# A change to a kernel

A Trainium2 kernel in raw Bass. Each change is traced through the code before it is run; then its result is given, and at the end why.

## The inputs

From the reference program:

~~~python
D_MODEL = 1024
BATCH = 1
SEQ = 128
DEPTH = 2
DEC_BATCH = 1
DEC_SEQ = 2048
PAST_LEN = 128
GRID_W = 64
D_MIX = D_MODEL
BRANCH_W = D_MIX // 4
Q_BLOCK = 128
ROPE_THETA = 10000.0
EPS = 1e-6
MLA_V = 64
MLA_HEADS = BRANCH_W // MLA_V
MLA_NOPE = 64
MLA_ROPE = 32
MLA_QK = MLA_NOPE + MLA_ROPE
MLA_Q_RANK = 192
MLA_KV_RANK = 128
MLA_W = MLA_HEADS * MLA_V
SSD_P = 64
SSD_HEADS = BRANCH_W // SSD_P
SSD_W = SSD_HEADS * SSD_P
SSD_GROUPS = 2
SSD_N = 64
SSD_CONV = 3
SSD_CHUNK = 128
SSD_CONV_CH = SSD_W + 2 * SSD_GROUPS * SSD_N
CF_W = BRANCH_W
CF_K = 31
GQA_HD = 64
GQA_HEADS = BRANCH_W // GQA_HD
GQA_KV_HEADS = 2
GQA_W = GQA_HEADS * GQA_HD
SPLITS = (MLA_Q_RANK, MLA_KV_RANK, MLA_ROPE, MLA_W,
          SSD_CONV_CH, 2 * SSD_HEADS, SSD_W,
          CF_W, CF_W, CF_W,
          GQA_W, GQA_KV_HEADS * GQA_HD, GQA_KV_HEADS * GQA_HD, GQA_W)
IN_W = sum(SPLITS)
kernel_name = 'hybrid_diffusion_mla_ssd_conformer_gqa'
~~~

The reference program's inputs, by name, type and shape:

~~~text
x_prompt: float32 [1, 128, 1024]
x_sample: float32 [1, 2048, 1024]
cache_mla_ckv: float32 [1, 2, 128, 128]
cache_mla_krope: float32 [1, 2, 128, 32]
cache_gqa_k: float32 [1, 2, 128, 2, 64]
cache_gqa_v: float32 [1, 2, 128, 2, 64]
state_ssd: float32 [1, 2, 2, 4, 64, 64]
c: float32 [1, 1024]
c_ctx: float32 [1024]
w_mod: float32 [2, 1024, 3072]
b_mod: float32 [2, 3072]
norm_g: float32 [2, 1024]
w_in: float32 [2, 1024, 2920]
w_out: float32 [2, 1024, 1024]
mla_q_norm_g: float32 [2, 192]
mla_w_uq: float32 [2, 192, 384]
mla_kv_norm_g: float32 [2, 128]
mla_w_ukv: float32 [2, 128, 512]
mla_q_head_g: float32 [2, 96]
mla_k_head_g: float32 [2, 96]
ssd_conv_w: float32 [2, 3, 512]
ssd_conv_b: float32 [2, 512]
ssd_dt_bias: float32 [2, 2, 4]
ssd_a_log: float32 [2, 2, 4]
ssd_d: float32 [2, 4]
ssd_norm_g: float32 [2, 256]
cf_conv_w: float32 [2, 31, 256]
cf_conv_b: float32 [2, 256]
cf_ln_g: float32 [2, 256]
cf_ln_b: float32 [2, 256]
gqa_q_g: float32 [2, 64]
gqa_k_g: float32 [2, 64]
~~~

## The kernel

This version passes the check below. Parts that the changes do not touch are left out, as marked.

~~~python
from contextlib import ExitStack
import numpy as np
import concourse.bass as bass
from concourse import mybir
F32 = mybir.dt.float32
F32R = mybir.dt.float32r
I32 = mybir.dt.int32
ALU = mybir.AluOpType
ACT = mybir.ActivationFunctionType
AX = mybir.AxisListType
P = 128
D = 1024
DC = D // P
DEPTH = 2
LAT = 2048
NLAT = LAT // P
# ... lines 17 to 25 left out
D_Q, D_K, D_V, D_G = 2152, 2408, 2536, 2664
IN_W = 2920
# ... lines 28 to 33 stand in the diff
        quarter = dim // 4
        inv = np.float32(THETA) ** (-np.arange(quarter, dtype=np.float32) / np.float32(quarter))
        row = np.repeat(np.arange(LAT // GRID_W), GRID_W).astype(np.float32)
        col = np.tile(np.arange(GRID_W), LAT // GRID_W).astype(np.float32)
# ... lines 38 to 47 left out
START = 1
class Chain:
    def __init__(self, eng, sem, per=0, n=0):
        self.eng, self.sem, self.base, self.per, self.k = eng, sem, n * per if per else 0, per, 0
    def __call__(self, ins):
        self.k += 1
        ins.then_inc(self.sem, 1)
        self.eng.wait_ge(self.sem, self.base + self.k + START)
    def go(self, ins):
        self.k += 1
        ins.then_inc(self.sem, 1)
    def settle(self):
        self.eng.wait_ge(self.sem, self.base + self.k + START)
    def tile(self, n):
        assert self.k in (0, self.per), (self.sem, self.k)
        self.base, self.k = n * self.per, 0
    def end(self):
        assert self.k in (0, self.per), (self.sem, self.k)
# ... lines 66 to 71 left out
def emit(ins, sem, eng, value):
    ins.then_inc(sem, 1)
    eng.wait_ge(sem, value + START)
def rsqrt_steps(dve, step, y, v, t):
    step(dve.tensor_scalar(y.bitcast(I32), v.bitcast(I32), -0.5, 1597463007.0, ALU.mult, ALU.add))
    for _ in range(3):
# ... lines 78 to 83 left out
class Scope:
    def __init__(self, nc, x, tag):
        self.nc, self.x, self.tag, self.sems = nc, x, tag, []
    def sb(self, name, shape, dt=F32):
        return self.x.enter_context(self.nc.sbuf_tensor(f"{self.tag}_{name}", shape, dt))
    def ps(self, name, shape):
        return self.x.enter_context(self.nc.psum_tensor(f"{self.tag}_{name}", shape, F32))
    def sem(self, name):
        self.sems.append(self.x.enter_context(self.nc.semaphore(f"{self.tag}_{name}")))
        return self.sems[-1]
    def start(self):
        for sem in self.sems:
            self.nc.gpsimd.sem_clear(sem)
            self.nc.gpsimd.sem_inc(sem, START)
        self.nc.all_engine_barrier()
    def block(self):
        self.start()
        return self.x.enter_context(self.nc.Block())
# ... lines 102 to 120 left out
def modulation_phase(nc, A, K, S, W):
    RING, NB = 4, 6
    with ExitStack() as x:
# ... lines 124 to 129 left out
        rows = s.sb("rows", [HD + 2, DEPTH, NB // 2, 512])
        ng = s.sb("ng", [P, DEPTH, DC])
# ... lines 132 to 136 left out
        small, cond, tanhed, silued, rowed, turned, kept, spread, gated, dch = (
            s.sem(n) for n in ("small", "cond", "tanhed", "silued", "rowed", "turned", "kept", "spread", "gated", "dch"))
        loaded = [s.sem(f"loaded{i}") for i in range(RING)]
# ... lines 140 to 146 left out
        def _(sp):
            def load(i):
                sp.dma_start(w[i % RING][:, :], A["w_mod"][i // DC, (i % DC) * P:(i % DC + 1) * P, :]).then_inc(loaded[i % RING], 16)
            with nc.allow_non_contiguous_dma(reason="small vectors, channels on partitions"):
# ... lines 151 to 154 left out
                for l in range(DEPTH):
                    sp.dma_start(ng[:, l, :], A["norm_g"][l].rearrange("(c p) -> p c", p=P)).then_inc(small, 16)
                    for h, (p0, p1) in enumerate(halves_):
                        src = A["b_mod"][l].rearrange("(i h n) -> i h n", h=2, n=512)[:, h, :]
# ... lines 159 to 177 left out
        def _(pe):
            pe.wait_ge(silued, 1 + START)
            for i in range(DEPTH * DC):
                l, c = divmod(i, DC)
                pe.wait_ge(loaded[i % RING], 16 * (i // RING + 1) + START)
                for blk in range(NB):
                    p0, p1 = halves_[blk % 2]
# ... lines 185 to 187 left out
            for l in range(DEPTH):
# ... lines 189 to 191 left out
                for m in range(2 * DC):
                    blk, at = divmod(m * P, 512)
                    p0, p1 = halves_[blk % 2]
# ... lines 195 to 209 left out
        def _(dve):
# ... lines 211 to 217 left out
            for l in range(DEPTH):
                dve.wait_ge(used, DC * (l + 1) + START)
                for p0, p1 in halves_:
                    for i in range(NB // 2):
                        ins = dve.tensor_tensor(rows[p0:p1, l, i, :], pm[l][i][p0:p1, :], bias[p0:p1, l, i, :], ALU.add)
# ... lines 223 to 225 left out
            for l in range(DEPTH):
                dve.wait_ge(turned, l + 1 + START)
                for k in range(2):
                    for h in range(2):
                        c, src = slice(4 * h, 4 * h + 4), turned_at(l, h)
                        step(dve.tensor_copy(K.mod[:, l, k, DC + 4 * h:DC + 4 * h + 4], src[:, c, k]))
                        ins = dve.scalar_tensor_tensor(K.mod[:, l, k, c], src[:, DC + 4 * h:DC + 4 * h + 4, k], 1.0, ng[:, l, c],
# ... lines 233 to 246 left out
def load_weight_rows(sp, A, l, parts, c, raw, loaded):
    at = 0
    for first, width in parts:
        sp.dma_start(raw[:, at:at + width], A["w_in"][l][c * P:(c + 1) * P, first:first + width]).then_inc(loaded, 16)
        at += width
class InputWeights:
    def __init__(self, nc, x, l):
        self.s = Scope(nc, x, f"w_in{l}")
        self.raw = [self.s.sb(f"raw{i}", [P, D]) for i in range(4)]
        self.loaded = [self.s.sem(f"loaded{i}") for i in range(4)]
        self.s.start()
    def load_first(self, sp, A, l):
        for c in range(4):
            load_weight_rows(sp, A, l, CHANNELS, c, self.raw[c], self.loaded[c])
    def add_parts(self, second):
# ... lines 262 to 267 stand in the diff
    act.activation(hi[:, c, 0:width], raw[:, 0:width], ACT.Copy).then_inc(done, 1)
def split_low(dve, hi, lo, raw, c, width, done):
    dve.tensor_tensor(lo[:, c, 0:width], raw[:, 0:width], hi[:, c, 0:width].bitcast(F32), ALU.subtract).then_inc(done, 1)
def channels_phase(nc, A, K, S, l, xin, W):
    hi, lo, hi_next, lo_next = W.hi[0], W.lo[0], W.hi[1], W.lo[1]
    with ExitStack() as x:
# ... lines 274 to 284 left out
        pT = s.ps("pT", [P, D])
# ... lines 286 to 357 left out
        def _(pe):
# ... lines 359 to 373 left out
            for g in range(NGRP + 1):
# ... lines 375 to 378 left out
                for i in range(4):
# ... lines 380 to 382 left out
                    for f in range(2):
                        cols = slice((2 * i + f) * P, (2 * i + f + 1) * P)
                        for c in range(DC):
                            if g == 0 and i == 0 and f == 0:
                                pe.wait_ge(q["w_lo"], c + 1 + START)
                            H, L = hh[g % 2][:, 0:n, c, :], hl[g % 2][:, 0:n, c, :]
# ... lines 389 to 396 left out
        def _(act):
            def square(m):
                act.wait_ge(q[f"x_loaded{m % 2}"], 16 * (m // 2 + 1) + START)
                if m >= 2:
                    act.wait_ge(q["lo_ready"], m - 1 + START)
                if m:
                    act.wait_ge(q["r_ready"], m + START)
                act.activation(hf[m % 2][:, :], xt[m % 2][:, :], ACT.Square, accum_out=pss[:, :]).then_inc(q["ss_ready"], 1)
# ... lines 405 to 455 left out
            for g in range(NGRP + 1):
                first = 2 * g + 2
# ... lines 458 to 481 left out
        def _(dve):
            setup = Chain(dve, q["setup"])
# ... lines 484 to 498 left out
            def low(m):
                g, u = divmod(m, 2)
                dve.wait_ge(q["hi_ready"], m + 1 + START)
                flat = [t[g % 2][:, u, :, :].rearrange("p c t -> p (c t)") for t in (hl, hh)]
                dve.tensor_tensor(flat[0], hf[m % 2][:, :], flat[1].bitcast(F32), ALU.subtract).then_inc(q["lo_ready"], 1)
# ... lines 504 to 509 left out
            def conv_x(g):
# ... lines 511 to 521 left out
                for k in (0, 2):
                    for f in range(4):
# ... lines 524 to 526 left out
                        ins = dve.scalar_tensor_tensor(XY[:, f, 0:w_], X[:, f, k:k + w_], cw[:, f, k:k + 1], XY[:, f, 0:w_],
# ... lines 528 to 549 left out
            for g in range(NGRP + 1):
                first = 2 * g + 2
# ... lines 552 to 570 left out
def gates_phase(nc, A, K, S, l, W):
    hi, lo, hi_next, lo_next = W.hi[1], W.lo[1], W.hi[0], W.lo[0]
# ... lines 573 to 575 left out
    with ExitStack() as x:
# ... lines 577 to 653 left out
        def _(dve):
# ... lines 655 to 658 left out
            def tap(i, k):
# ... lines 660 to 662 left out
                for f in range(2):
# ... lines 664 to 670 left out
                    ins = dve.scalar_tensor_tensor(y, win[i][:, f, k:k + WIN], fw[:, f, k:k + 1], y, ALU.mult, ALU.add)
# ... lines 672 to 693 left out
def heads_phase(nc, A, K, S, l, W):
    hi, lo = W.hi[0], W.lo[0]
    NE = A_G + NDT
    with ExitStack() as x:
# ... lines 698 to 738 left out
        def _(sp):
# ... lines 740 to 751 left out
            for n in range(NT + 2):
                if n < NT:
                    rows = slice(n * P, (n + 1) * P)
# ... lines 755 to 767 left out
                if n >= 2:
# ... lines 769 to 777 left out
                    for o in range(2):
                        part = slice(o * HD, (o + 1) * HD)
# ... lines 780 to 805 left out
        def _(pe):
            def project(n, out, a, e):
                for c in range(DC):
                    H, L = ht[n % 2][:, 0, c, :], ht[n % 2][:, 1, c, :]
# ... lines 810 to 847 left out
        def _(act):
            def square(out, src, n, total):
                return act.activation(out, src, ACT.Square, scale=float(n) ** -0.5, accum_out=total)
# ... lines 851 to 888 left out
        def _(dve):
            setup = Chain(dve, q["gains"])
# ... lines 891 to 917 left out
            def heads(m):
                def rows(a, b_, w_):
# ... lines 920 to 946 left out
            def lows(m):
                dve.wait_ge(q["qst_ready"], m + 1 + START)
                dve.tensor_tensor(QST[:, 1, :, :], bQ[0:QK, :].rearrange("p (h t) -> p h t", h=4), QST[:, 0, :, :].bitcast(F32),
                                  ALU.subtract).then_inc(q["qlow_ready"], 1)
                dve.wait_ge(q["kst_ready"], m + 1 + START)
                dve.tensor_tensor(KST[:, 1, :, :], bR[0:QK, :].rearrange("p (h t) -> p h t", h=4), KST[:, 0, :, :].bitcast(F32),
                                  ALU.subtract).then_inc(q["klow_ready"], 1)
                dve.wait_ge(q["gst_ready"], m + 1 + START)
                dve.tensor_tensor(GST[:, :, 1, :], bG[:, 0:3 * P].rearrange("p (k t) -> p k t", k=3), GST[:, :, 0, :].bitcast(F32),
                                  ALU.subtract).then_inc(q["glow_ready"], 1)
            for n in range(NT + 2):
# ... lines 958 to 961 left out
                if 1 <= n <= NT:
# ... lines 963 to 969 stand in the diff
    NR = 3
    BACK = [CTX] + list(range(NLAT - 1, -1, -1))
    FWD = [CTX] + list(range(NLAT))
    PIECES = [(1537, NT * P + 2), (1025, 1537), (513, 1025), (1, 513)]
    with ExitStack() as x:
# ... lines 975 to 979 left out
        xd = s.sb("xd", [P, NT, W4])
# ... lines 981 to 988 stand in the diff
        T = s.sb("T", [P, 2, 4, HD])
# ... lines 990 to 1024 left out
        def diagonal(ap, h):
            rows = slice(h // 2 * HD, h // 2 * HD + HD)
            return ap[rows, h * HD:(h + 1) * HD]
        @block.sync
        def _(sp):
# ... lines 1030 to 1075 left out
            sp.wait_ge(q["c_stored"], 80 + START)
        @block.gpsimd
        def _(pool):
            zero = Chain(pool, q["zeroed"])
            zero(pool.memset(si[:, :, :, :], 0.0))
# ... lines 1081 to 1086 stand in the diff
                n = BACK[i]
                pe.wait_ge(q[f"x_loaded{piece(n)}"], 16 + START)
# ... lines 1089 to 1100 left out
            def scores(k):
# ... lines 1102 to 1105 left out
                for grp in range(2):
                    rows = slice(grp * HD, (grp + 1) * HD)
# ... lines 1108 to 1190 left out
        def _(act):
# ... lines 1192 to 1205 left out
            def rows(k):
# ... lines 1207 to 1266 left out
        def _(dve):
# ... lines 1268 to 1297 left out
            def update(new, old, decay, made_, done):
                for h in range(4):
                    ins = dve.scalar_tensor_tensor(diagonal(new, h), diagonal(old, h), decay[h // 2 * HD:h // 2 * HD + HD, h:h + 1],
# ... lines 1301 to 1303 left out
            def first_state(new, made_, done):
                for grp in range(2):
                    rows, at = slice(grp * HD, (grp + 1) * HD), slice(2 * grp * HD, (2 * grp + 2) * HD)
# ... lines 1307 to 1312 left out
                small_(dve.tensor_reduce(ss[:, :], c["sq"][:, :, :], AX.X, ALU.add))
# ... lines 1314 to 1360 left out
            for k in range(NT):
# ... lines 1362 to 1385 left out
                dve.wait_ge(q["y_done"], k + 1 + START)
                if ctx:
                    dve.wait_ge(q["xd_ready"], NT + START)
                rest = xd[:, n, :] if ctx else T[:, 0, :, :].rearrange("p h d -> p (h d)")
                emit(dve.tensor_tensor(y[:, :], pY[:, 0:W4], rest, ALU.add), q["y_read"], dve, k + 1)
                dve.wait_ge(q[f"stored{k % 3}"], 16 * (k // 3) + START)
# ... lines 1392 to 1400 stand in the diff
    WIDE = LAT // 1024
    NT_Q = QB // P
# ... lines 1403 to 1417 stand in the diff
        acc = [s.sb(f"acc{i}", [P, QB]) for i in range(2)]
        OTs = s.sb("OTs", [P, 512])
        rden = s.sb("rden", [P, NT_Q])
        mx = s.sb("mx", [P, NT_Q, WIDE + 1])
# ... lines 1422 to 1449 stand in the diff
                if h >= 2:
                    sp.wait_ge(q["pv_done"], (h - 1) * PER * NKT + START)
                sp.dma_start(V[h % 2][:, :, :], S.V[h, :, 0:NKT, :]).then_inc(q[f"v_loaded{h % 2}"], 16)
            load_v(0)
# ... lines 1454 to 1468 stand in the diff
                        sp.wait_ge(q["o_ready"], 8 * B + 8 + START)
                    rows = slice(b * QB + half * 512, b * QB + half * 512 + 512)
                    sp.dma_start(S.O[rows, h * HD:(h + 1) * HD].rearrange("(t p) d -> p t d", p=P),
# ... lines 1472 to 1490 stand in the diff
                    o, pair = h % 2, (h - NMLA) // 2
                    khi, klo, qhi, qlo = S.KG[pair, 0], S.KG[pair, 1], S.QG[o, pair, 0], S.QG[o, pair, 1]
                    keys, toks = slice(0, KEYS), slice(0, LAT)
                    for half in range(2):
                        pool.dma_start(K1[par][half * HD:(half + 1) * HD, :], khi[:, keys]).then_inc(a, 16)
                    pool.dma_start(Q1[par][0:HD, :], qhi[:, toks]).then_inc(a, 16)
                    pool.dma_start(Q2[par][HD:P, :], qhi[:, toks]).then_inc(a, 16)
                    pool.dma_start(Q1[par][HD:P, :], qlo[:, toks]).then_inc(a, 16)
                    pool.dma_start(K2[par][HD:P, :], klo[:, keys]).then_inc(b, 16)
            zero, summed, ones = Chain(pool, q["zeroed"]), Chain(pool, q["c_summed"]), Chain(pool, q["ones"])
            load(0)
            zero(pool.memset(mtm[:, :, :], 0.0))
            for i in range(2):
                ones(pool.memset(K1[i][QK:RM, :].bitcast(F32), 1.0))
            load(1)
# ... lines 1506 to 1512 stand in the diff
                    zero(pool.memset(K2[h % 2][0:HD, :].bitcast(F32), 0.0))
                    pool.memset(K2[h % 2][0:1, :].bitcast(F32), 1.0).then_inc(q["ones_set"], 1)
                load(h)
        @block.tensor
        def _(pe):
            def fill(B, r):
# ... lines 1519 to 1538 left out
                else:
                    t, w = divmod(r - 1, WIDE)
                    q0 = b * QB + t * P
                    for c in range(2):
# ... lines 1543 to 1547 left out
                        else:
                            qt, kt = Q2[par][HD:P, q0:q0 + P], K1[par][HD:P, k0:k0 + 512]
                        mm = pe.matmul(out[:, c * 512:(c + 1) * 512], qt, kt, start=True, stop=True)
                mm.then_inc(q["p1_done"], 1)
            def context_scores():
# ... lines 1553 to 1559 stand in the diff
                for h in range(NH):
                    mm = pe.transpose(p1[:, h * P:(h + 1) * P], cP[:, h, :], K.ident[:, :])
                mm.then_inc(q["c_t_done"], 1)
            def context_values():
                pe.wait_ge(q["c_t_ready"], 1 + START)
                pe.wait_ge(q["c_v_loaded"], 16 + START)
                for h in range(NH):
                    mm = pe.matmul(p1[:, h * HD:(h + 1) * HD], cPT[:, h, :], cV[:, h, :], start=True, stop=True)
                mm.then_inc(q["c_pv_done"], 1)
            def max_row(B):
                mt, rows = (mtm, QK + 1) if is_mla(B // PER) else (mtg, 1)
# ... lines 1571 to 1660 left out
        def _(act):
# ... lines 1662 to 1666 left out
            def context_exp(hs):
                act.wait_ge(q["c_mx_ready"], 1 + START)
                for h in hs:
                    act.activation(cP[:, h, :], p1[:, h * P:(h + 1) * P], ACT.Exp, bias=cmx[:, h:h + 1],
                                   accum_out=csum[:, h:h + 1]).then_inc(q["c_e_ready"], 1)
            def context_copy():
                act.wait_ge(q["c_t_done"], 1 + START)
                act.activation(cPT[:, :, :], p1[:, :], ACT.Copy).then_inc(q["c_t_ready"], 1)
            def copy_ot(B):
                act.wait_ge(q["pv_done"], (B + 1) * NKT + START)
                if B:
                    act.wait_ge(q["turned"], B + START)
                act.activation(OTs[:, :], OT[:, :], ACT.Copy).then_inc(q["ot_copied"], 1)
            def output(B, half):
                act.wait_ge(q["turned"], B + 1 + START)
                if B >= 2:
                    act.wait_ge(q[f"stored{B % 2}"], 32 * (B // 2) + START)
                for t in range(4):
# ... lines 1685 to 1690 stand in the diff
                for u in range(NKT):
                    unit = B * NKT + u
# ... lines 1693 to 1697 left out
                    act.activation(Pb[unit % NPB][:, :], ST[unit % 2][:, :], ACT.Exp).then_inc(q["exp_done"], 1)
                    if u == 1 and B:
# ... lines 1700 to 1705 stand in the diff
                        context_copy()
                    if u == NKT - 1 and B < NSB - 1:
                        row(B + 1)
            copy_ot(NSB - 1)
# ... lines 1710 to 1712 left out
        def _(dve):
            def reduce(B, r):
                dve.wait_ge(q["p1_done"], B * NKT + r + 1 + START)
# ... lines 1716 to 1737 left out
            def context_output():
# ... lines 1739 to 1741 left out
                dve.tensor_tensor(cO[:, :, :], p1[:, 0:NH * HD].rearrange("p (h d) -> p h d", d=HD),
                                  csum[:, :].unsqueeze(2).broadcast_to([P, NH, HD]), ALU.mult).then_inc(q["c_o_ready"], 1)
            def add(B, u):
# ... lines 1745 to 1750 left out
                if u == 1:
                    if B >= 2:
                        dve.wait_ge(q["den_done"], B - 1 + START)
                    ins = dve.tensor_tensor(sums[:, :], Pb[(unit - 1) % NPB][:, :], prob[:, :], ALU.add)
# ... lines 1755 to 1760 stand in the diff
            for B in range(NSB):
                h, b = divmod(B, PER)
                for u in range(NKT):
                    if B < NSB - 1:
# ... lines 1765 to 1768 left out
                        add(B, u - 1)
                    if B == NSB - 1 and u == 6:
# ... lines 1771 to 1793 stand in the diff
        oTh = [s.sb(f"oTh{i}", [P, DC, P], F32R) for i in range(2)]
        oTl = [s.sb(f"oTl{i}", [P, DC, P], F32R) for i in range(2)]
# ... lines 1796 to 1810 stand in the diff
                body(n, n, 0, True, True)
            with eng.Fori(0, NLAT // 2 - 2) as j:
# ... lines 1813 to 1818 left out
        def _(sp):
            def load(n, par):
                rows = bass.ds(n * P, P)
                sp.dma_start(C[par][:, :, :], S.YC[:, :, bass.ds(YC_CTX if is_ctx(n) else n * P, P)].rearrange("f p t -> p f t")).then_inc(loaded[par], 16)
                sp.dma_start(O[par][:, :], S.O[rows, :]).then_inc(loaded[par], 16)
# ... lines 1824 to 1848 stand in the diff
                    load_x(n + 1, 1 - par)
                sp.wait_ge(y_ready, n + 1 + START)
                sp.dma_start(xout[bass.ds(n * P, P), :], Y[par][:, :]).then_inc(stored[par], 16)
# ... lines 1852 to 1863 left out
            sp.wait_ge(stored[0], 16 * (NT + 1) // 2 + START)
            sp.wait_ge(stored[1], 16 * NLAT // 2 + START)
# ... lines 1866 to 1875 stand in the diff
                pe.wait_ge(pg_ready, 2 * n + 2 + START)
                for c in range(DC):
                    mm = pe.transpose(pT[par][:, c * P:(c + 1) * P], og[par][:, c * P:(c + 1) * P], K.ident[:, :])
                mm.then_inc(t_done, 1)
            def body(n, par, cnt, turn_next=True, conv_next=True):
                pe.wait_ge(lo_ready, n + 1 + START)
                pe.wait_ge(tch, (0 if isinstance(n, int) and n < 2 else n - 1) + START)
                if conv_next:
                    turn_conv(n + 2, par, cnt + 1)
                for half in range(2):
                    cols = slice(half * 512, (half + 1) * 512)
                    for c in range(DC):
# ... lines 1888 to 1890 left out
                        pe.matmul(pY[par][:, cols], oTh[par][:, c, :], wl[:, c, cols], start=False, stop=False)
                        mm = pe.matmul(pY[par][:, cols], oTl[par][:, c, :], wh[:, c, cols], start=False, stop=(c == DC - 1))
                mm.then_inc(y_done, 1)
# ... lines 1894 to 1900 stand in the diff
                for u in range(2):
                    body(j * 2 + (u + 2), u, j + 1)
            body(NLAT - 2, 0, NLAT // 2 - 1)
            body(NLAT - 1, 1, NLAT // 2 - 1, True, False)
            body(CTX, 0, NLAT // 2, False, False)
# ... lines 1906 to 1919 stand in the diff
                act.wait_ge(y_done, (0 if isinstance(n, int) and n < 2 else n - 1) + START)
                act.activation(oTh[par][:, :, :], pT[par][:, :], ACT.Copy).then_inc(ot_ready, 1)
                if more and not (isinstance(n, int) and n == 0):
                    square(n + 1, 1 - par, j + par)
            walk(act, body)
# ... lines 1925 to 1935 stand in the diff
                conv = pT[par][:, 0:256]
                step(dve.bn_stats(cst[:, :], conv))
# ... lines 1938 to 1944 left out
                dve.wait_ge(sq_ready, n + 1 + START)
                step(dve.tensor_scalar(vv[:, 0:1], vv[:, 0:1], 1.0 / 256, EPS, ALU.mult, ALU.add))
                rsqrt_steps(dve, step, rr[:, :], vv[:, :], tt[:, :])
# ... lines 1948 to 1955 stand in the diff
                emit(dve.tensor_tensor(out[:, 512:768], g[:, 512:768], c1[:, :], ALU.mult), og_ready, dve, n + 1)
            def low(n, par):
                dve.wait_ge(ot_ready, n + 1 + START)
                emit(dve.tensor_tensor(oTl[par][:, :, :].rearrange("p c t -> p (c t)"), pT[par][:, :],
# ... lines 1960 to 1970 stand in the diff
                if more:
                    low(n + 1, 1 - par)
                dve.wait_ge(y_done, n + 1 + START)
# ... lines 1974 to 1976 left out
                emit(dve.tensor_tensor(Y[par][:, :], X[par][:, :], Y[par][:, :], ALU.add), y_ready, dve, n + 1)
            walk(dve, body)
        @block.gpsimd
# ... lines 1980 to 1990 stand in the diff
                if ahead:
# ... lines 1992 to 2010 left out
class Scratch:
    def __init__(self, nc):
        def dram(name, *shape):
            return nc.dram_tensor(f"scratch_{name}", shape, F32, kind="Internal").ap()
        self.QM = dram("QM", 2, 4, QK, NT * P)
        self.KM = dram("KM", 2, 4, QK, NSLOT * P)
        self.QG = dram("QG", 2, 2, 2, HD, NT * P)
        self.KG = dram("KG", 2, 2, HD, NSLOT * P)
        self.V = dram("V", NH, P, NSLOT, HD)
        self.G = dram("G", NT * P, D)
        self.DT = dram("DT", NT * P, 8)
        self.HT = dram("HT", NT, P, 2, DC * P)
        self.GATE = dram("GATE", 2 * DEPTH, P, D)
        self.XC = dram("XC", 4, P, NT * P + 2)
        self.GR = dram("GR", 2, P, YC_CTX + P + 1 + KW - 1)
        self.YC = dram("YC", 2, P, YC_CTX + P + 1)
        self.O = dram("O", NT * P, 768)
        self.X1 = dram("X1", NT * P, D)
class Persistent:
    def __init__(self, nc, x):
        def sb(name, shape):
            return x.enter_context(nc.sbuf_tensor(name, shape, F32))
        self.ident = sb("ident", [P, P])
        self.ident2 = sb("ident2", [P, HD])
        self.ones = sb("ones", [P, P])
        self.tri = sb("tri", [P, 4, P])
        self.mod = sb("mod", [P, DEPTH, 2, 2 * DC])
        self.ht_loaded = [x.enter_context(nc.semaphore(f"ht_loaded{i}")) for i in range(2)]
        self.qk_loaded = [[x.enter_context(nc.semaphore(f"qk_loaded{i}{part}")) for part in "ab"] for i in range(2)]
def build(nc, A):
    S = Scratch(nc)
    with ExitStack() as x:
        K = Persistent(nc, x)
        constants_phase(nc, K, S)
        weights = ExitStack()
        W = InputWeights(nc, weights, 0)
        modulation_phase(nc, A, K, S, W)
        for l in range(DEPTH):
            xin = A["x"] if l == 0 else S.X1
            xout = A["y"] if l == DEPTH - 1 else S.X1
            with ExitStack() as second:
                W.add_parts(second)
                channels_phase(nc, A, K, S, l, xin, W)
# ... lines 2054 to 2066 stand in the diff
    from concourse.bass_utils import run_bass_kernel_spmd
    arrays = {n: np.asarray(inputs[n]) for n in INPUTS if n not in ("x", "rope")}
    arrays["x"] = np.concatenate([np.asarray(inputs["x_sample"])[0], np.asarray(inputs["x_prompt"])[0]], 0)
    arrays["rope"] = rope_table()
    nc = bacc.Bacc("TRN2", target_bir_lowering=False, num_devices=1)
    A, feeds = {}, {}
    for n, shape in INPUTS.items():
        A[n] = nc.dram_tensor(f"in_{n}", shape, F32, kind="ExternalInput").ap()
        feeds[f"in_{n}"] = np.ascontiguousarray(arrays[n])
    for n, shape in OUTPUTS.items():
        A[n] = nc.dram_tensor(f"out_{n}", shape, F32, kind="ExternalOutput").ap()
# ... lines 2078 to 2081 left out
~~~

## The check

Each version is built for the chip and then run in the instruction-level simulator with its race detector on. The run must end, and the outputs must be finite and agree with the reference within bounds. A version can fail by a data race, a semaphore race, a deadlock, NaN or inf, wrong values, a read of memory that it has not written, or a refusal by the build. The simulator fills memory that was never written with NaN and refuses most reads of bytes that still belong to an earlier tile.

## Change 1, to the kernel above

~~~diff
--- before.py
+++ after.py
@@ -28,6 +28,9 @@
 NDT = B_Z - B_DT
 QR, KVR, ROPE, NOPE, QK, HD = 192, 128, 32, 64, 96, 64
 NH = 8
+KEYS = (NLAT + 1) * P
+NMLA = 4
+PART_LOADS = ((32, 80), (32, 16))
 KW = 31
 def rope_table():
     def tab(dim):
@@ -262,6 +265,20 @@
         self.hi, self.lo = [self.s.sb("hi0", [P, DC, D], F32R)], [self.s.sb("lo0", [P, DC, D], F32R)]
         for name, parts in (("hi1", self.hi), ("lo1", self.lo)):
             parts.append(second.enter_context(self.s.nc.sbuf_tensor(f"{self.s.tag}_{name}", [P, DC, D], F32R)))
+class FirstHead:
+    def __init__(self, nc, x, l):
+        s = Scope(nc, x, f"first{l}")
+        self.K1 = s.sb("K1", [P, KEYS], F32R)
+        self.Q1 = s.sb("Q1", [P, LAT], F32R)
+class OutputAhead:
+    def __init__(self, nc, x, l, spare):
+        s = Scope(nc, x, f"ahead{l}")
+        self.hi, self.lo = s.sb("hi", [P, DC, D], F32R), s.sb("lo", [P, DC, D], F32R)
+        self.ng, self.lg, self.lb = (s.sb(n, [P, 256]) for n in ("ng", "lg", "lb"))
+        self.raw = [spare[1], spare[3]]
+        self.G = [t[:, :] for t in self.raw]
+        self.O = [t[:, 0:768] for t in (spare[0], spare[2])]
+        self.C = [t[:, 768:D].rearrange("p (f t) -> p f t", f=2) for t in (spare[0], spare[2])]
 def h_loads(sweep, n):
     return sweep * ((NT + 1) // 2 if n % 2 == 0 else NT // 2) + n // 2 + 1
 def split_high(act, hi, raw, c, width, done):
@@ -963,7 +980,11 @@
                     heads(n - 1)
                 if n >= 2:
                     lows(n - 2)
-def scan_phase(nc, A, K, S, l):
+def head_loads(l, h, part):
+    first, rest = PART_LOADS[part]
+    before = [g for g in range(h % 2, h + 1, 2)]
+    return l * 2 * (first + rest) + sum(first if g < NMLA else rest for g in before)
+def scan_phase(nc, A, K, S, l, F, spare):
     W4 = 4 * HD
     AFTER, BEFORE, UPTO, FROM = range(4)
     LEFT, INTO, OUT, WHOLE, LEFT_B, WHOLE_B = range(6)
@@ -981,8 +1002,8 @@
         SB = s.sb("SB", [P, NLAT, W4])
         SF = [s.sb(f"SF{i}", [P, W4]) for i in range(2)]
         SC = s.sb("SC", [P, 2, W4])
-        R = [s.sb(f"R{i}", [P, 2, 4, P]) for i in range(NR)]
-        L = [s.sb(f"L{i}", [P, 2, 4, P]) for i in range(2)]
+        R = [t[:, :].rearrange("p (a h t) -> p a h t", a=2, h=4) for t in spare[0:NR]]
+        L = [spare[NR][:, :].rearrange("p (a h t) -> p a h t", a=2, h=4), s.sb("L1", [P, 2, 4, P])]
         G = s.sb("G", [P, 2, 2, P])
         xw = [s.sb(f"xw{i}", [P, 4, HD]) for i in range(2)]
         xdt = [s.sb(f"xdt{i}", [P, 2, 4, HD]) for i in range(2)]
@@ -1081,6 +1102,10 @@
             zero(pool.memset(SB[:, :, :], 0.0))
             zero(pool.memset(SC[:, :, :], 0.0))
             zero(pool.memset(SF[0][:, :], 0.0))
+            pool.dma_start(F.Q1[0:QK, :], S.QM[0, 0, :, 0:LAT]).then_inc(K.qk_loaded[0][0], 16)
+            pool.wait_ge(q["c_stored"], 80 + START)
+            pool.dma_start(F.K1[0:QK, :], S.KM[0, 0, :, 0:KEYS]).then_inc(K.qk_loaded[0][0], 16)
+            pool.wait_ge(K.qk_loaded[0][0], head_loads(l, 0, 0))
         @block.tensor
         def _(pe):
             def turn(i):
@@ -1392,9 +1417,8 @@
                 dve.scalar_tensor_tensor(OB[k % 3][:, :], y[:, :], 0.5, Z[:, n, :], ALU.mult, ALU.mult).then_inc(q["ob_ready"], 1)
 def conv_at(n, half):
     return LAT + 2 * half if is_ctx(n) else n * P + half
-def attention_phase(nc, A, K, S, l):
+def attention_phase(nc, A, K, S, l, F, O, spare):
     NKT = NLAT + 1
-    KEYS = NKT * P
     QB = 1024
     NSB = NH * LAT // QB
     PER = LAT // QB
@@ -1403,15 +1427,14 @@
     DVE_ADDS = list(range(1, NKT))
     NADD = len(DVE_ADDS)
     NPB = 5
-    NMLA = 4
     RM = QK + 1
     def is_mla(h):
         return h < NMLA
     with ExitStack() as x:
         s = Scope(nc, x, f"attn{l}")
-        K1 = [s.sb(f"K1{i}", [P, KEYS], F32R) for i in range(2)]
+        K1 = [F.K1, s.sb("K11", [P, KEYS], F32R)]
+        Q1 = [F.Q1, s.sb("Q11", [P, LAT], F32R)]
         K2 = [s.sb(f"K2{i}", [P, KEYS], F32R) for i in range(2)]
-        Q1 = [s.sb(f"Q1{i}", [P, LAT], F32R) for i in range(2)]
         Q2 = [s.sb(f"Q2{i}", [P, LAT], F32R) for i in range(2)]
         V = [s.sb(f"V{i}", [P, NKT, HD]) for i in range(2)]
         Pb = [s.sb(f"Pb{i}", [P, QB]) for i in range(NPB)]
@@ -1422,28 +1445,23 @@
         mtm = s.sb("mtm", [P, NT_Q, QK + 1])
         mtg = s.sb("mtg", [P, NT_Q, 1])
         Ost = [s.sb(f"Ost{i}", [P, 4, 2 * HD]) for i in range(2)]
-        cQ = s.sb("cQ", [QK, 2, NH, P])
-        cK = s.sb("cK", [QK, 2, NH, P])
+        cQ, cK = ([r[:, :].rearrange("r (h t) -> r h t", t=P) for r in spare[2 * i:2 * i + 2]] for i in range(2))
         cV = s.sb("cV", [P, NH, HD])
         cmx = s.sb("cmx", [P, NH])
         csum = s.sb("csum", [P, NH])
         cP = s.sb("cP", [P, NH, P])
-        cPT = s.sb("cPT", [P, NH, P])
-        cO = s.sb("cO", [P, NH, HD])
+        cPT, cO = cP, cV
         p1 = s.ps("p1", [P, QB])
         ST = [s.ps(f"ST{i}", [P, QB]) for i in range(2)]
         OT = s.ps("OT", [P, 512])
         misc = s.ps("misc", [P, 512])
         names = ("v_loaded0 v_loaded1 zeroed ones ones_set st_done exp_done pv_done acc_done "
                  "p1_done red_done negm_ready mrow_done mrow_ready ot_copied den_done rden_ready turned o_ready "
-                 "stored0 stored1 c_loaded c_v_loaded c_summed c_s_done c_mx_ready c_e_ready c_t_done c_t_ready c_pv_done c_r_ready c_o_ready c_stored").split()
+                 "stored0 stored1 c_loaded c_v_loaded c_summed c_s_done c_mx_ready c_e_ready c_t_done c_t_ready c_pv_done c_r_ready c_o_ready c_stored w_loaded0 w_loaded1 w_high w_low gains halved ahead_loaded").split()
         q = {n: s.sem(n) for n in names}
         block = s.block()
         def loads(h, part):
-            first, rest = ((32, 80), (32, 16))[part]
-            per_layer = 2 * (first + rest)
-            before = [g for g in range(h % 2, h + 1, 2)]
-            return l * per_layer + sum(first if is_mla(g) else rest for g in before)
+            return head_loads(l, h, part)
         @block.sync
         def _(sp):
             def load_v(h):
@@ -1454,15 +1472,39 @@
             load_v(1)
             ctx_q, ctx_k = slice(CTX * P, NT * P), slice((CTX + 1) * P, NSLOT * P)
             for part in range(2):
-                sp.dma_start(cQ[:, part, 0:NMLA, :], S.QM[part, :, :, ctx_q].rearrange("h r t -> r h t")).then_inc(q["c_loaded"], 16)
-                sp.dma_start(cK[:, part, 0:NMLA, :], S.KM[part, :, :, ctx_k].rearrange("h r t -> r h t")).then_inc(q["c_loaded"], 16)
+                sp.dma_start(cQ[part][0:QK, 0:NMLA, :], S.QM[part, :, :, ctx_q].rearrange("h r t -> r h t")).then_inc(q["c_loaded"], 16)
+                sp.dma_start(cK[part][0:QK, 0:NMLA, :], S.KM[part, :, :, ctx_k].rearrange("h r t -> r h t")).then_inc(q["c_loaded"], 16)
                 for h in range(NMLA, NH):
                     o, pair = h % 2, (h - NMLA) // 2
-                    sp.dma_start(cQ[0:HD, part, h, :], S.QG[o, pair, part, :, ctx_q]).then_inc(q["c_loaded"], 16)
-                    sp.dma_start(cK[0:HD, part, h, :], S.KG[pair, part, :, ctx_k]).then_inc(q["c_loaded"], 16)
+                    sp.dma_start(cQ[part][0:HD, h, :], S.QG[o, pair, part, :, ctx_q]).then_inc(q["c_loaded"], 16)
+                    sp.dma_start(cK[part][0:HD, h, :], S.KG[pair, part, :, ctx_k]).then_inc(q["c_loaded"], 16)
             sp.dma_start(cV[:, :, :], S.V[:, :, CTX + 1, :].rearrange("h p d -> p h d")).then_inc(q["c_v_loaded"], 16)
+            with nc.allow_non_contiguous_dma(reason="broadcast gains"):
+                for t_, src in ((O.ng, "ssd_norm_g"), (O.lg, "cf_ln_g"), (O.lb, "cf_ln_b")):
+                    sp.dma_start(t_[:, :], A[src][l].partition_broadcast(P)).then_inc(q["gains"], 16)
+            def load_weights(c):
+                if c < 2:
+                    sp.wait_ge(q["c_summed"], 4 + START)
+                else:
+                    sp.wait_ge(q["w_low"], c - 1 + START)
+                sp.dma_start(O.raw[c % 2][:, :], A["w_out"][l, c * P:(c + 1) * P, :]).then_inc(q[f"w_loaded{c % 2}"], 16)
+            def load_ahead():
+                sp.wait_ge(q["w_low"], DC + START)
+                sp.wait_ge(q["c_s_done"], 1 + START)
+                for n in range(2):
+                    sp.dma_start(O.C[n], S.YC[:, :, n * P:(n + 1) * P].rearrange("f p t -> p f t")).then_inc(q["ahead_loaded"], 16)
+                    sp.dma_start(O.G[n], S.G[n * P:(n + 1) * P, :]).then_inc(q["ahead_loaded"], 16)
+            def load_ahead_o():
+                sp.wait_ge(q["stored0"], 32 * NSB // 2 + START)
+                sp.wait_ge(q["stored1"], 32 * (NSB // 2 - 1) + START)
+                for n in range(2):
+                    sp.dma_start(O.O[n], S.O[n * P:(n + 1) * P, :]).then_inc(q["ahead_loaded"], 16)
             for B in range(NSB):
                 h, b = divmod(B, PER)
+                if B == NSB - 2:
+                    load_ahead()
+                if B == NSB - 1:
+                    load_ahead_o()
                 sp.wait_ge(q["o_ready"], 8 * B + 4 + START)
                 for half in range(2):
                     if half:
@@ -1472,19 +1514,24 @@
                                  Ost[B % 2][:, :, half * HD:(half + 1) * HD]).then_inc(q[f"stored{B % 2}"], 16)
                 if b == PER - 1 and h + 2 < NH:
                     load_v(h + 2)
+                if B < DC // 2:
+                    load_weights(2 * B)
+                    load_weights(2 * B + 1)
             sp.wait_ge(q["c_o_ready"], 1 + START)
             sp.dma_start(S.O[CTX * P:, 0:NH * HD], cO[:, :, :].rearrange("p h d -> p (h d)")).then_inc(q["c_stored"], 16)
             for i in range(2):
                 sp.wait_ge(q[f"stored{i}"], 32 * NSB // 2 + START)
             sp.wait_ge(q["c_stored"], 16 + START)
+            sp.wait_ge(q["ahead_loaded"], 96 + START)
         @block.gpsimd
         def _(pool):
             def load(h):
                 par, (a, b) = h % 2, K.qk_loaded[h % 2]
                 if is_mla(h):
                     khi, klo, qhi, qlo = S.KM[0, h], S.KM[1, h], S.QM[0, h], S.QM[1, h]
-                    pool.dma_start(K1[par][0:QK, :], khi[:, 0:KEYS]).then_inc(a, 16)
-                    pool.dma_start(Q1[par][0:QK, :], qhi[:, 0:LAT]).then_inc(a, 16)
+                    if h:
+                        pool.dma_start(K1[par][0:QK, :], khi[:, 0:KEYS]).then_inc(a, 16)
+                        pool.dma_start(Q1[par][0:QK, :], qhi[:, 0:LAT]).then_inc(a, 16)
                     pool.dma_start(K2[par][0:QK, :], klo[:, 0:KEYS]).then_inc(b, 16)
                     pool.dma_start(Q2[par][0:QK, :], qlo[:, 0:LAT]).then_inc(b, 16)
                 else:
@@ -1506,7 +1553,7 @@
             pool.wait_ge(q["c_loaded"], 16 * 20 + START)
             for t_ in (cQ, cK):
                 for rows, hs in ((slice(0, QK), slice(0, NMLA)), (slice(0, HD), slice(NMLA, NH))):
-                    summed(pool.tensor_tensor(t_[rows, 0, hs, :], t_[rows, 0, hs, :], t_[rows, 1, hs, :], ALU.add))
+                    summed(pool.tensor_tensor(t_[0][rows, hs, :], t_[0][rows, hs, :], t_[1][rows, hs, :], ALU.add))
             for h in range(2, NH):
                 pool.wait_ge(q["st_done"], (h - 1) * PER * NKT + START)
                 if h in (NMLA, NMLA + 1):
@@ -1553,7 +1600,7 @@
                 pe.wait_ge(q["c_summed"], 4 + START)
                 for h in range(NH):
                     rows = slice(0, QK if is_mla(h) else HD)
-                    mm = pe.matmul(p1[:, h * P:(h + 1) * P], cQ[rows, 0, h, :], cK[rows, 0, h, :], start=True, stop=True)
+                    mm = pe.matmul(p1[:, h * P:(h + 1) * P], cQ[0][rows, h, :], cK[0][rows, h, :], start=True, stop=True)
                 mm.then_inc(q["c_s_done"], 1)
             def context_turn():
                 pe.wait_ge(q["c_e_ready"], NH + START)
@@ -1685,6 +1732,9 @@
                     at = t * P + half * HD
                     act.activation(Ost[B % 2][:, t, half * HD:(half + 1) * HD], misc[:, at:at + HD], ACT.Copy,
                                    scale=rden[:, half * 4 + t:half * 4 + t + 1]).then_inc(q["o_ready"], 1)
+            def high(c):
+                act.wait_ge(q[f"w_loaded{c % 2}"], 16 * (c // 2 + 1) + START)
+                act.activation(O.hi[:, c, :], O.raw[c % 2][:, :], ACT.Copy).then_inc(q["w_high"], 1)
             row(0)
             for B in range(NSB):
                 h, b = divmod(B, PER)
@@ -1700,6 +1750,8 @@
                         copy_ot(B - 1)
                     if u in (9, 12) and B:
                         output(B - 1, u // 3 - 3)
+                    if 2 <= B < 2 + DC // 2 and u in (4, 7):
+                        high(2 * (B - 2) + u // 7)
                     if B == NSB - 1 and 7 <= u <= 10:
                         context_exp((2 * u - 14, 2 * u - 13))
                     elif B == NSB - 1 and u == 14:
@@ -1755,6 +1807,13 @@
                 else:
                     ins = dve.tensor_tensor(sums[:, :], sums[:, :], prob[:, :], ALU.add)
                 ins.then_inc(q["acc_done"], 1)
+            def low(c):
+                dve.wait_ge(q["w_high"], c + 1 + START)
+                dve.tensor_tensor(O.lo[:, c, :], O.raw[c % 2][:, :], O.hi[:, c, :].bitcast(F32), ALU.subtract).then_inc(q["w_low"], 1)
+            def halve_gains():
+                dve.wait_ge(q["gains"], 48 + START)
+                for t_, by in ((O.lg, 0.5), (O.lb, 0.5), (O.ng, 2.0)):
+                    dve.tensor_scalar(t_[:, :], t_[:, :], by, None, ALU.mult)
             for r in range(NKT):
                 reduce(0, r)
             maxima(0)
@@ -1771,23 +1830,29 @@
                         context_maxima()
                     if u == 4 and B:
                         inverse(B - 1)
+                    if 2 <= B < 2 + DC // 2 and u in (6, 9):
+                        low(2 * (B - 2) + u // 9)
+                    if B == NSB - 1 and u == 16:
+                        halve_gains()
                 add(B, NKT - 1)
             inverse(NSB - 1)
             context_output()
-def output_phase(nc, A, K, S, l, xin, xout, W=None):
+def output_phase(nc, A, K, S, l, xin, xout, ahead, W):
     with ExitStack() as x:
         s = Scope(nc, x, f"out{l}")
-        wr = [s.sb(f"wr{i}", [P, D]) for i in range(2)]
-        wh, wl = s.sb("wh", [P, DC, D], F32R), s.sb("wl", [P, DC, D], F32R)
+        wh, wl = ahead.hi, ahead.lo
         O = [s.sb(f"O{i}", [P, 768]) for i in range(2)]
         C = [s.sb(f"C{i}", [P, 2, P]) for i in range(2)]
+        ng, lg, lb = ahead.ng, ahead.lg, ahead.lb
         cst = s.sb("cst", [P, 6])
         mv = s.sb("mv", [P, 2])
         md = s.sb("md", [P, 1])
         vv, rr, tt = (s.sb(n, [P, 2]) for n in ("vv", "rr", "tt"))
         ct, cth, c1, sq = (s.sb(n, [P, 256]) for n in ("ct", "cth", "c1", "sq"))
-        ng, lg, lb = (s.sb(n, [P, 256]) for n in ("ng", "lg", "lb"))
         G = [s.sb(f"G{i}", [P, D]) for i in range(2)]
+        def inputs(n, par):
+            t = ahead if isinstance(n, int) and n < 2 else None
+            return (t.O[n], t.C[n], t.G[n]) if t else (O[par], C[par], G[par])
         X = [s.sb(f"X{i}", [P, D]) for i in range(2)]
         og = [s.sb(f"og{i}", [P, D]) for i in range(2)]
         gate = s.sb("gate", [P, 2, D])
@@ -1796,15 +1861,13 @@
         Y = [s.sb(f"Y{i}", [P, D]) for i in range(2)]
         pT = [s.ps(f"pT{i}", [P, D]) for i in range(2)]
         pY = [s.ps(f"pY{i}", [P, D]) for i in range(2)]
-        raw = wr + Y
-        w_loaded = [s.sem(f"w_loaded{i}") for i in range(len(raw))]
-        w_high, w_low, pg_ready, lo_ready = (s.sem(n) for n in ("w_high", "w_low", "pg_ready", "lo_ready"))
+        pg_ready, lo_ready = s.sem("pg_ready"), s.sem("lo_ready")
         loaded = [s.sem(f"loaded{i}") for i in range(2)]
         x_loaded = [s.sem(f"x_loaded{i}") for i in range(2)]
         stored = [s.sem(f"stored{i}") for i in range(2)]
-        og_ready, t_done, ot_ready, y_done, y_ready, dch, tch, gains, halved, ct_done, sq_ready, c_ready, cth_ready = (
+        og_ready, t_done, ot_ready, y_done, y_ready, dch, tch, gains, ct_done, sq_ready, c_ready, cth_ready = (
             s.sem(n) for n in ("og_ready", "t_done", "ot_ready", "y_done", "y_ready", "dve_steps", "scaled", "gains",
-                               "halved", "ct_done", "sq_ready", "c_ready", "cth_ready"))
+                               "ct_done", "sq_ready", "c_ready", "cth_ready"))
         block = s.block()
         def walk(eng, body):
             for n in range(2):
@@ -1824,25 +1887,17 @@
                 sp.dma_start(G[par][:, :], S.G[rows, :]).then_inc(loaded[par], 16)
             def load_x(n, par):
                 sp.dma_start(X[par][:, :], xin[bass.ds(n * P, P), :]).then_inc(x_loaded[par], 16)
-            load(0, 0)
             load_x(0, 0)
-            load(1, 1)
-            with nc.allow_non_contiguous_dma(reason="broadcast gains"):
-                for t_, src in ((ng, "ssd_norm_g"), (lg, "cf_ln_g"), (lb, "cf_ln_b")):
-                    sp.dma_start(t_[:, :], A[src][l].partition_broadcast(P)).then_inc(gains, 16)
+            load(2, 0)
+            load(3, 1)
             for k in range(2):
                 sp.dma_start(gate[:, k, :], S.GATE[2 * l + k, :, :]).then_inc(gains, 16)
-            for c in range(DC):
-                if c >= len(raw):
-                    sp.wait_ge(w_low, c - len(raw) + 1 + START)
-                sp.dma_start(raw[c % len(raw)][:, :], A["w_out"][l, c * P:(c + 1) * P, :]).then_inc(w_loaded[c % len(raw)], 16)
             def load_later(n, par):
                 sp.wait_ge(og_ready, n - 1 + START)
                 sp.wait_ge(pg_ready, 2 * n - 2 + START)
                 load(n, par)
-            load_later(2, 0)
             def body(n, par, load_b, load_xt):
-                if load_b:
+                if load_b and not (isinstance(n, int) and n == 0):
                     load_later(n + 3, 1 - par)
                 if load_xt:
                     sp.wait_ge(y_ready, n + START)
@@ -1866,10 +1921,10 @@
         @block.tensor
         def _(pe):
             def turn_conv(n, par, cnt):
-                pe.wait_ge(loaded[par], cnt * 48 + 48 + START)
+                pe.wait_ge(loaded[par], cnt * 48 + START)
                 pe.wait_ge(lo_ready, (0 if isinstance(n, int) and n < 2 else n - 1) + START)
                 for f in range(2):
-                    mm = pe.transpose(pT[par][:, f * P:(f + 1) * P], C[par][:, f, :], K.ident[:, :])
+                    mm = pe.transpose(pT[par][:, f * P:(f + 1) * P], inputs(n, par)[1][:, f, :], K.ident[:, :])
                 mm.then_inc(ct_done, 1)
             def turn(n, par):
                 pe.wait_ge(og_ready, n + 1 + START)
@@ -1894,7 +1949,6 @@
             turn_conv(0, 0, 0)
             turn_conv(1, 1, 0)
             turn(0, 0)
-            pe.wait_ge(w_low, DC + START)
             body(0, 0, 0)
             body(1, 1, 0)
             with pe.Fori(0, NLAT // 2 - 2) as j:
@@ -1906,14 +1960,11 @@
         @block.scalar
         def _(act):
             def square(n, par, cnt):
-                act.wait_ge(loaded[par], cnt * 48 + 48 + START)
-                emit(act.activation(sq[:, :], O[par][:, 512:768], ACT.Square, accum_out=vv[:, 0:1]), sq_ready, act, n + 1)
+                act.wait_ge(loaded[par], cnt * 48 + START)
+                emit(act.activation(sq[:, :], inputs(n, par)[0][:, 512:768], ACT.Square, accum_out=vv[:, 0:1]), sq_ready, act, n + 1)
                 act.wait_ge(c_ready, n + 1 + START)
                 emit(act.activation(cth[:, :], ct[:, :], ACT.Tanh), cth_ready, act, n + 1)
             square(0, 0, 0)
-            for c in range(DC):
-                act.wait_ge(w_loaded[c % len(raw)], 16 * (c // len(raw)) + 16 + START)
-                act.activation(wh[:, c, :], raw[c % len(raw)][:, :], ACT.Copy).then_inc(w_high, 1)
             square(1, 1, 0)
             def body(n, par, j, more, ahead):
                 act.wait_ge(t_done, n + 1 + START)
@@ -1925,11 +1976,6 @@
         @block.vector
         def _(dve):
             step = Chain(dve, dch, 22)
-            setup = Chain(dve, halved)
-            dve.wait_ge(gains, 80 + START)
-            setup(dve.tensor_scalar(lg[:, :], lg[:, :], 0.5, None, ALU.mult))
-            setup(dve.tensor_scalar(lb[:, :], lb[:, :], 0.5, None, ALU.mult))
-            setup(dve.tensor_scalar(ng[:, :], ng[:, :], 2.0, None, ALU.mult))
             def gates(n, par, cnt):
                 step.tile(n)
                 dve.wait_ge(ct_done, n + 1 + START)
@@ -1948,8 +1994,8 @@
                 step(dve.tensor_scalar(ct[:, :], conv, mv[:, 0:1], rr[:, 1:2], ALU.subtract, ALU.mult))
                 step(dve.tensor_tensor(ct[:, :], ct[:, :], lg[:, :], ALU.mult))
                 emit(dve.tensor_tensor(ct[:, :], ct[:, :], lb[:, :], ALU.add), c_ready, dve, n + 1)
-                dve.wait_ge(loaded[par], cnt * 48 + 48 + START)
-                g, o, out = G[par], O[par], og[par]
+                dve.wait_ge(loaded[par], cnt * 48 + START)
+                (o, _, g), out = inputs(n, par), og[par]
                 step.go(dve.scalar_tensor_tensor(out[:, 256:512], o[:, 512:768], rr[:, 0:1], ng[:, :], ALU.mult, ALU.mult))
                 dve.wait_ge(cth_ready, n + 1 + START)
                 step(dve.scalar_tensor_tensor(c1[:, :], cth[:, :], 1.0, ct[:, :], ALU.add, ALU.mult))
@@ -1960,11 +2006,9 @@
                                        oTh[par][:, :, :].rearrange("p c t -> p (c t)").bitcast(F32), ALU.subtract),
                      lo_ready, dve, n + 1)
             gates(0, 0, 0)
-            for c in range(DC):
-                dve.wait_ge(w_high, c + 1 + START)
-                emit(dve.tensor_tensor(wl[:, c, :], raw[c % len(raw)][:, :], wh[:, c, :].bitcast(F32), ALU.subtract), w_low, dve, c + 1)
+            low(0, 0)
             gates(1, 1, 0)
-            low(0, 0)
+            dve.wait_ge(gains, 32 + START)
             def body(n, par, j, more, ahead):
                 if ahead:
                     gates(n + 2, par, j + 1)
@@ -1980,11 +2024,12 @@
         def _(pool):
             gated = Chain(pool, pg_ready, 2)
             def gates(n, par, cnt):
-                pool.wait_ge(loaded[par], cnt * 48 + 48 + START)
+                pool.wait_ge(loaded[par], cnt * 48 + START)
                 pool.wait_ge(t_done, (0 if isinstance(n, int) and n < 2 else n - 1) + START)
                 gated.tile(n)
+                o, _, g = inputs(n, par)
                 for g0, o0 in ((0, 0), (768, 256)):
-                    gated(pool.tensor_tensor(og[par][:, g0:g0 + 256], G[par][:, g0:g0 + 256], O[par][:, o0:o0 + 256], ALU.mult))
+                    gated(pool.tensor_tensor(og[par][:, g0:g0 + 256], g[:, g0:g0 + 256], o[:, o0:o0 + 256], ALU.mult))
             gates(0, 0, 0)
             gates(1, 1, 0)
             def body(n, par, j, more, ahead):
@@ -2054,13 +2099,14 @@
                 gates_phase(nc, A, K, S, l, W)
             heads_phase(nc, A, K, S, l, W)
             weights.close()
-            scan_phase(nc, A, K, S, l)
-            attention_phase(nc, A, K, S, l)
-            if l + 1 < DEPTH:
-                W = InputWeights(nc, weights, l + 1)
-                output_phase(nc, A, K, S, l, xin, xout, W)
-            else:
-                output_phase(nc, A, K, S, l, xin, xout)
+            W = InputWeights(nc, weights, l + 1)
+            with ExitStack() as first:
+                F = FirstHead(nc, first, l)
+                scan_phase(nc, A, K, S, l, F, W.raw)
+                with ExitStack() as ahead:
+                    O = OutputAhead(nc, ahead, l, W.raw)
+                    attention_phase(nc, A, K, S, l, F, O, W.raw)
+                    output_phase(nc, A, K, S, l, xin, xout, O, W if l + 1 < DEPTH else None)
         weights.close()
 def kernel(**inputs):
     import concourse.bacc as bacc
~~~

### Trace

1. Hunks in order.
 - Constants `KEYS`, `NMLA`, `PART_LOADS` move to module level.
 - `FirstHead` (K1, Q1) and `OutputAhead` (hi, lo, ng, lg, lb, plus views of `spare`) are new.
 - `head_loads` is factored out.
 - The scan takes R and L[0] from `spare`, and its pool queue preloads F.Q1 and F.K1.
 - Attention: K1[0] and Q1[0] come from F, cQ/cK are views of `spare`, cPT aliases cP, cO aliases cV, and seven semaphores are new. sp, act and dve gain w_out loads, `high`/`low` splits, gain halving and loads ahead.
 - Output: weight loads and splits are removed, `inputs(n, par)` picks the ahead buffers for n < 2, `loaded` counts drop by 48, and DVE's prologue is reordered.
 - `build` opens W before the scan and nests the F and O stacks.

2. Head loads. For even heads in part 0, per layer: 32 + 32 + 80 + 80 = 224 = 2*(32+80). The scan issues two DMAs of 16 on `K.qk_loaded[0][0]` and waits for `l*224 + 32`. Attention skips those two through `if h:` and waits on the same total. The count agrees. F.Q1 and F.K1 are written in rows 0 to 95, and row 96 still comes from `ones(pool.memset(K1[i][QK:RM, :]...` through K1[0] = F.K1.

3. Space in attention, in bytes per partition.
 - W.raw 16384, F 8704 + 8192 = 16896, O 65536 + 3072 = 68608: together 101888.
 - Attention's own: K11 8704, Q11 8192, K2 17408, Q2 16384, V 8704, Pb 20480, acc 8192, OTs 2048, rden 32, mx 96, mtm 3104, mtg 32, Ost 4096, cV 2048, cmx and csum 64, cP 4096: together 103680.
 - Persistent: 512 + 256 + 512 + 2048 + 256 = 3584.
 - Total 209152. The Trainium skill's SBUF page leaves about 208 KiB = 212992 after the descriptor scratch. It fits by about 3,700 bytes, all sizes being multiples of 32. PSUM is unchanged.

4. Aliases of `spare` in attention. cQ = spare[0:2] and cK = spare[2:4], so O.raw = spare[1] and spare[3] are the low parts cQ[1] and cK[1]. Could w_out land before the pool sums read them? `load_weights(0)` and `load_weights(1)` hold `sp.wait_ge(q["c_summed"], 4 + START)`, and the four `summed` adds are the last readers. Closed by that wait. c = 2 waits for w_low 1 and c = 3 for w_low 2, so raw is free of DVE's subtraction, which itself followed `w_high`.

5. Does the sp queue stall against act and dve? Block B's stores wait for `o_ready` up to 8B+8, given by act at trip B+1, u = 9 and 12.
 - c = 0, 1 are loaded after B = 0's stores, around trip 1; act's `high(0)` is at trip 2, u = 4.
 - c = 2 is issued after B = 1's stores, around trip 2, u = 12, and needs w_low 1 from DVE at trip 2, u = 6. `high(2)` is at trip 3.
 - c = 6, 7 follow B = 3's stores around trip 4; `high(6)` is at trip 5, u = 4.
 u // 7 gives 0, 1 for u = 4, 7, and u // 9 gives 0, 1 for 6, 9, so c runs 0 to 7. No cycle appears.

6. Loads ahead. At B = 14 sp waits for w_low 8 and c_s_done. G then overwrites spare[1] and spare[3] after the last `low`, and C overwrites columns 768:1024 of cQ[0]/cK[0] after the context score matmuls. O.O waits for stored0 = 32*8 (even blocks 0 to 14) and stored1 = 32*7; the block not waited for, B = 15, writes rows from 1024, while the loads read rows 0 to 255. Six DMAs give 96, matching the final wait. The lines that place `context_scores` in the PE loop are left out.

7. cPT = cP: the copy waits for `c_t_done`, after the transposes that read cP. cO = cV: the guard ahead of `context_output`'s write is left out. `halve_gains` has three disjoint in-place operations after `gains` 48. Its readers are in the next phase, behind `all_engine_barrier` in `start`.

8. Output, load counts. `load(2, 0)` and `load(3, 1)` give each `loaded[par]` its first 48. n = 0, 1 use cnt = 0 and need nothing; n = 2, 3 use cnt = 1 and need 48. Consistent. sp's body(0) skips `load_later(3)`, already issued. `gains` now carries two gate DMAs = 32, matching `dve.wait_ge(gains, 32 + START)`.

9. Output, DVE prologue. The new order is `gates(0, 0, 0)`, `low(0, 0)`, `gates(1, 1, 0)`; before, `low(0, 0)` came after `gates(1, 1, 0)`. Is anything `low(0, 0)` waits for dependent on `gates(1)`? `low` begins with `dve.wait_ge(ot_ready, n + 1 + START)`, at n = 0 the value 2. The increment is in act's body: `act.activation(oTh[par]..., pT[par]..., ACT.Copy).then_inc(ot_ready, 1)`, reached through `walk(act, body)`.

10. Act's queue before that body: `square(0, 0, 0)`, then `square(1, 1, 0)`, with the weight loop between them removed. `square(1, 1, 0)` holds
 `act.wait_ge(c_ready, n + 1 + START)`, at n = 1 the value 3.
 c_ready starts at 1. DVE raises it once per `gates` call, by `emit(dve.tensor_tensor(ct..., lb..., ALU.add), c_ready, dve, n + 1)`. After `gates(0)` it is 2; only `gates(1, 1, 0)` makes it 3.

11. Could the first `ot_ready` come from elsewhere? Act's body has `if more and not (... n == 0): square(n + 1, ...)`, so tile 1's square is indeed the prologue one, issued ahead of body(0). No other printed line increments `ot_ready` or `c_ready`. Each engine issues its own stream in order.

12. Can `gates(0)` itself finish, so that the blocked point is reached? PE runs `turn_conv(0)`, giving ct_done; act's Square gives sq_ready; DVE gives c_ready 2; act's Tanh gives cth_ready; og_ready becomes 2; pool's gates(0) and PE's `turn(0, 0)` give t_done. At that point:
 - act sits at c_ready >= 3;
 - DVE sits at ot_ready >= 2, whose producer is behind act's wait;
 - PE in body(0) waits for `lo_ready`, which `low(0)` gives.
 The cycle is DVE low(0) -> act body(0) -> act square(1) -> DVE gates(1) -> DVE low(0). In the earlier order `gates(1)` came first, so c_ready 3 was available.

13. Ranking. The cycle in the output phase of layer 0 holds on every schedule and depends on no timing. The space total fits, and the `spare` aliases checked in attention are closed by c_summed, w_low and c_s_done. No earlier fault is shown. The forecast is that the run reaches the first output phase and stops with DVE, act and PE waiting on each other.

Verdict before the run: it deadlocks (chance of passing: 3 in 100).

### Result

The version deadlocked.

~~~text
DeadlockException: Deadlock detected!
simulate(): machine quiescent with 9 timeline(s) still parked — deadlock:
  Core 0: DVE waits for ACT, ACT waits for DVE.
  The program has branches, so an instruction said to be still to come may never run.
  Core 0: DVE is stuck at I-18790 (TensorTensor, kernel.py:2005): out0_ot_ready (Sem215) is 1 and must be >= 2. ACT I-18659 (Activation, kernel.py:1972) would add 1, but comes 2 instructions after I-18655, where ACT is stuck; 6 more instructions would add to it.
  Core 0: ACT is stuck at I-18655 (Activation, kernel.py:1966): out0_c_ready (Sem207) is 2 and must be >= 3. DVE I-18831 (TensorTensor, kernel.py:1996) would add 1, but comes 22 instructions after I-18790, where DVE is stuck; 5 more instructions would add to it.
  Core 0: PE is stuck at I-18182 (EventSemaphore, just before kernel.py:1927): out0_lo_ready (Sem170) is 1 and must be >= 2. DVE I-18790 (TensorTensor, kernel.py:2005) would add 1, but DVE is stuck at it; 6 more instructions would add to it.
  Core 0: PL is stuck at I-19277 (TensorTensor, kernel.py:2032): out0_t_done (Sem216) is 2 and must be >= 3. PE I-18207 (Matmult, kernel.py:1933) would add 1, but comes 24 instructions after I-18182, where PE is stuck; 5 more instructions would add to it.
  Core 0: SP is stuck at I-18021 (DMACopy, kernel.py:1906): o
~~~

## Trying a fix

Step 12 of the trace found this cycle. DVE's `out0_ot_ready` (1, needs 2) is the wait of `low(0, 0)`; ACT's `out0_c_ready` (2, needs 3) is that of `square(1, 1, 0)`. PE and PL wait downstream; SP's line is cut. `gates(1, 1, 0)` must come first.

~~~diff
--- before.py
+++ after.py
@@ -2007,6 +2007,6 @@
                      lo_ready, dve, n + 1)
             gates(0, 0, 0)
+            gates(1, 1, 0)
             low(0, 0)
-            gates(1, 1, 0)
             dve.wait_ge(gains, 32 + START)
             def body(n, par, j, more, ahead):
~~~

With `gates(1, 1, 0)` first, `c_ready` reaches 3, ACT leaves `square(1, 1, 0)` and its body raises `ot_ready` to 2 for `low(0, 0)`. No count or space changes. The load counts recount correctly: eight loads on parity 0 give 8 * 48 for the context tile. The remaining risk is a left-out load into `W.raw` that may overlap the first two tiles' views; SP reached its first store without a reported race, so this weighs little. Chance of passing: 85 in 100.

The patched version passed the check.

The run bears out the cycle, and the patched version, not run on a chip, passes the check. The swap cures the fault with no added wait, but gives up the change's early `low(0, 0)`. The cause's "`gates(1, 1, 0)` must come first" is too strong: body(0)'s Copy ahead of `square(1, 1, 0)` on act would also break the cycle. The try's doubt about `W.raw` rested on left-out lines. That SP reached its first store says nothing of a load that may be queued behind that store; only the patched run settles the doubt, and for the check alone.

## Why change 1 failed

The rule comes from the code and the Trainium skill: each engine runs its own stream, the ScalarE and VectorE queues being strict FIFO, and an unsatisfiable set of semaphore waits hangs. Before the change DVE's prologue order protected act's early square: its `c_ready` came from `gates(1, 1, 0)`, ahead of which DVE waited for nothing from act's body(0). A chip would hang too (not run).

The trace in hindsight. The forecast of a deadlock was right. Steps 9 to 12 decided it, and they hold. Step 13 is wrong to put PE among engines that wait on each other: the messages give DVE and ACT alone as the cycle, and PE only waits behind DVE.

Recounted: space 101888 + 103680 + 3584 = 209152, about 3,700 below the limit of about 208 KiB; head loads 224 per layer; six ahead DMAs give 96.

Steps 6 and 7 left the place of `context_scores` and the guard before `context_output`'s write to left-out lines. The patched version keeps both, along with the space total and the `spare` aliases, so these doubts are settled for the check.

To carry over. When calls are reordered on one engine, write out each partner engine's stream beside them, as far as the producer of each wait in the moved call. Check that no producer stands, directly or through further waits, behind a wait that only a call now after the moved one can satisfy.
